# A change to a kernel

A Trainium2 kernel in raw Bass. Each change is traced through the code before it is run; then its result is given, and at the end why.

## The inputs

From the reference program:

~~~python
D_MODEL = 1024
BATCH = 1
SEQ = 512
DEPTH = 1
HEAD_DIM = 64
N_ATT_HEADS = (D_MODEL // 2) // HEAD_DIM
N_RWKV_HEADS = (D_MODEL // 2) // HEAD_DIM
ATT_W = N_ATT_HEADS * HEAD_DIM
RWKV_W = N_RWKV_HEADS * HEAD_DIM
MIX_W = ATT_W + RWKV_W
GRID_W = 64
WIN_H = 8
WIN_W = 16
ROWS_PER_BLOCK = 2
D_DECAY_LORA = 64
D_AAA_LORA = 64
D_GATE_LORA = 128
N_DIR = 2
SHIFT_W = 3 * RWKV_W + N_DIR * D_DECAY_LORA + N_DIR * D_AAA_LORA + D_GATE_LORA
IN_PROJ_W = 3 * ATT_W + SHIFT_W
N_EXPERTS = 32
TOP_K = 4
D_EXPERT = D_MODEL
SWIGLU_ALPHA = 1.702
SWIGLU_LIMIT = 7.0
EXPERT_BLOCK = 128
RMS_EPS = 1e-5
GN_EPS = 64e-5
kernel_name = "hybrid_na2d_birwkv7_moe_block"
_drawn_inputs = setup_inputs
def setup_inputs(seed: int = 0) -> dict:
    key = jax.random.key(seed)
    ks = jax.random.split(key, 32)
    L, D, C = DEPTH, D_MODEL, RWKV_W
    nrm = lambda k, s, sc: jax.random.normal(k, s, jnp.float32) * sc
    return {
        "x": nrm(ks[0], (BATCH, SEQ, D), 1.0),
        "norm1_w": 1.0 + nrm(ks[1], (L, D), 0.05),
        "w_in": nrm(ks[2], (L, D, IN_PROJ_W), D ** -0.5),
        "attn_rpb": nrm(ks[3], (L, N_ATT_HEADS, 2 * WIN_H - 1, 2 * WIN_W - 1), 0.1),
        "attn_norm_w": 1.0 + nrm(ks[4], (L, ATT_W), 0.05),
        "rwkv_mu_prev": jax.random.uniform(ks[5], (L, SHIFT_W), jnp.float32, 0.0, 0.5),
        "rwkv_mu_next": jax.random.uniform(ks[6], (L, SHIFT_W), jnp.float32, 0.0, 0.5),
        "rwkv_w0": nrm(ks[7], (L, N_DIR, C), 0.5),
        "rwkv_w2": nrm(ks[8], (L, N_DIR, D_DECAY_LORA, C), 0.1),
        "rwkv_a0": nrm(ks[9], (L, N_DIR, C), 0.5),
        "rwkv_a2": nrm(ks[10], (L, N_DIR, D_AAA_LORA, C), 0.1),
        "rwkv_g2": nrm(ks[11], (L, D_GATE_LORA, C), D_GATE_LORA ** -0.5),
        "rwkv_k_k": 0.85 + nrm(ks[12], (L, C), 0.05),
        "rwkv_k_a": 1.0 + nrm(ks[13], (L, C), 0.05),
        "rwkv_r_k": nrm(ks[14], (L, N_RWKV_HEADS, HEAD_DIM), 0.1),
        "rwkv_ln_w": 1.0 + nrm(ks[15], (L, C), 0.05),
        "rwkv_ln_b": nrm(ks[16], (L, C), 0.01),
        "w_o": nrm(ks[17], (L, MIX_W, D), MIX_W ** -0.5),
        "norm2_w": 1.0 + nrm(ks[18], (L, D), 0.05),
        "router_w": nrm(ks[19], (L, D, N_EXPERTS), D ** -0.5),
        "router_b": nrm(ks[20], (L, N_EXPERTS), 0.01),
        "expert_w_up": nrm(ks[21], (L, N_EXPERTS, D, 2 * D_EXPERT), D ** -0.5),
        "expert_b_up": nrm(ks[22], (L, N_EXPERTS, 2 * D_EXPERT), 0.01),
        "expert_w_down": nrm(ks[23], (L, N_EXPERTS, D_EXPERT, D), D_EXPERT ** -0.5),
        "expert_b_down": nrm(ks[24], (L, N_EXPERTS, D), 0.01),
        "final_norm_w": 1.0 + nrm(ks[25], (D,), 0.05),
    }
def setup_inputs(seed=0):
    import zlib
    import numpy as np
    out = dict(_drawn_inputs(seed))
    spreads = {}
    factors = {'rwkv_ln_b': 7.773, 'expert_b_up': 8.0, 'expert_b_down': 8.0}
    for name, (base, spread) in spreads.items():
        noise = np.random.default_rng([zlib.crc32(name.encode()), seed]).standard_normal(out[name].shape)
        drawn = base * np.exp(spread * noise) if base else spread * noise
        out[name] = __import__('jax').numpy.asarray(drawn.astype(out[name].dtype))
    for name, factor in factors.items():
        out[name] = (out[name] * factor).astype(out[name].dtype)
    return out
~~~

## The kernel

This version passes the check below. Parts that the changes do not touch are left out, as marked.

~~~python
from contextlib import ExitStack
import numpy as np
import concourse.bass as bass
from concourse import mybir
ALU = mybir.AluOpType
ACT = mybir.ActivationFunctionType
AX = mybir.AxisListType
F32 = mybir.dt.float32
F32R = mybir.dt.float32r
BF16 = mybir.dt.bfloat16
I32 = mybir.dt.int32
U32 = mybir.dt.uint32
P = 128
D = 1024
T = 512
NT = T // P
KD = D // P
HD = 64
NH = 8
C = NH * HD
NPAIR = NH // 2
GRID = 64
ROWS = T // GRID
WIN = 16
# ... lines 25 to 34 left out
ds = bass.ds
L = 64
NLEV = 6
NCK = T // L
ORDER = (8, 5, 6, 4, 7, 3, 2, 1, 0)
class Banks:
    def __init__(self, sem, name, psum, keys, banks=None):
        n = len(psum)
        self.psum = psum
        self.per = [0] * n
        self.at = {}
        for i, k in enumerate(keys):
            b = banks[i] if banks else i % n
            self.at[k] = (b, self.per[b])
            self.per[b] += 1
        assert len(self.at) == len(keys)
        self.filled = [sem(f"{name}_filled{b}") for b in range(n)]
        self.freed = [sem(f"{name}_freed{b}") for b in range(n)]
    def tile(self, key):
        return self.psum[self.at[key][0]]
    def fill_sem(self, key):
        return self.filled[self.at[key][0]]
    def free_sem(self, key):
        return self.freed[self.at[key][0]]
    def count(self, it, key):
        b, o = self.at[key]
        return it * self.per[b] + (o + 1)
    def before(self, it, key):
        return self.count(it, key)
    def after(self, it, key):
        b, o = self.at[key]
        return it * self.per[b] + (o + 2)
# ... lines 67 to 86 left out
    def __init__(self, eng, sem, it=0, per=0):
        self.eng, self.sem, self.base, self.n = eng, sem, it * per, 0
# ... lines 89 to 96 left out
        sem = phase_semaphores(nc, ctx, "proj")
        x, PTa, PT, ident, vec = (keep[k] for k in ("x", "PTa", "PTb", "ident", "vec"))
        KK, w2s, a2s, sg, aa, E3, kds, mid, Gn, QR, KD_, AD = (
            keep[k] for k in ("KK", "w2s", "a2s", "sg", "aa", "E3", "kds", "mid", "Gn", "QR", "KD", "AD"))
# ... lines 101 to 140 left out
        turned = sem("x_turned")
# ... lines 142 to 167 left out
        prodp = sem("ka_done")
        B = Banks(sem, "inproj", psum, [(h, j) for h in range(2) for j in range(3)])
# ... lines 170 to 450 left out
            def bonus():
                dve.wait_ge(prodp, 4)
                ch(dve.tensor_tensor(kds[:, :], kds[:, :], Ps, ALU.add))
                ch(dve.scalar_tensor_tensor(out=E3[:, :], in0=rr, scalar=vec[:, rows["r_k"][0]:rows["r_k"][0] + 1], in1=kds[:, :],
                                            op0=ALU.mult, op1=ALU.mult))
# ... lines 456 to 519 left out
            def bank(key):
                pe.wait_ge(Q.free_sem(key), Q.before(0, key))
                return Q.tile(key)
            def lora(what, w, src):
                dst = [bank(("L", what, z)) for z in range(2)]
                for z in range(2):
                    pe.matmul(dst[z][:, :], w[half[z], 0, :], PT[half[z], src, :], start=True, stop=True)\
                      .then_inc(Q.fill_sem(("L", what, z)), 1)
# ... lines 528 to 560 left out
QC = 16
KC = 2 * QC
# ... lines 563 to 568 left out
def trip_banks():
    keys, banks = [], []
    def use(key, bank):
        keys.append(key)
        banks.append(bank)
    for q in range(4):
# ... lines 575 to 590 stand in the diff
        for g in range(2):
            use(("Z", lv, g), 2 * g)
        if i >= 1:
            use(("aT", i - 1), 6)
        if i < NPAIR:
            use(("aS", i), 4 + i % 2)
        if i == 0:
            for hf in range(2):
                use(("vw", hf), 6 + hf)
        if lv < NLEV:
            for g in range(2):
# ... lines 602 to 608 stand in the diff
        use(("U1", g), 4 + g)
    for b in range(2):
        use(("V", b), 6 + b)
    for h in range(2):
        use(("A", h), h)
# ... lines 614 to 619 stand in the diff
def mixer(nc, psum, ext, keep):
    rows, nrows = vec_rows()
    with ExitStack() as ctx:
        sb = lambda name, shape, dt=F32: ctx.enter_context(nc.sbuf_tensor("mixer_" + name, shape, dt))
        sem = phase_semaphores(nc, ctx, "mixer")
        PA, PT, ident, vec, Y, att = (keep[k] for k in ("PTa", "PTb", "ident", "vec", "rk", "att"))
        banks = keep["psum"]
        R0, K0, V0, DW, DA, DG = 0, 4, 8, 12, 13, 14
        VN, coef = keep["VN"], keep["coef"]
        half = [slice(HD * h, HD * h + HD) for h in range(2)]
        SC = keep["x"][:, :, :].rearrange("p t d -> p (t d)").rearrange("p (n h k) -> p n h k", n=NCK, h=2)
        KK, w2s, a2s, sg, aa, E3, kds, mid, Gn, QR, KD, AD, consts = (
            keep[k] for k in ("KK", "w2s", "a2s", "sg", "aa", "E3", "kds", "mid", "Gn", "QR", "KD", "AD", "consts"))
        sc = sb("scores", [P, 2, 2, 2 * P])
        pT = sb("probs", [P, 2, 4, P])
        wide_v = sb("v_columns", [P, NPAIR, 2 * P])
        vw = sb("v_windows", [P, 2, C])
# ... lines 637 to 643 left out
        scmask = consts[:, 0:512]
        ntmask = consts[:, 512:768]
        lvmask = [consts[:, 768 + L * i:768 + L * i + L] for i in range(NLEV)]
        ident2 = consts[:, 768 + L * NLEV:768 + L * NLEV + L]
        at = 832 + L * NLEV
        headone = consts[:, at:at + 2]
# ... lines 650 to 656 left out
        nat = [[sb(f"nat{z}{a}", [P, NT, P]) for a in range(3)] for z in range(2)]
        NTm = sb("nt", [P, 2, 4, 2, L])
        X = [sb(f"x{g}", [P, 4, 2, L]) for g in range(2)]
# ... lines 660 to 669 left out
        tmp = E3
# ... lines 671 to 681 left out
        prod = sem("qr_done")
        prodp = sem("ka_done")
        csum = sem("coef_input_done")
        x1c = sem("x1_masked")
# ... lines 686 to 694 left out
        sa_done = sem("sa_done")
        st_filled = sem("state_filled")
# ... lines 697 to 702 stand in the diff
            return 4 * (u // 2) + u % 2, 4 * (u // 2) + u % 2 + 2
        def previous_trip(eng, it):
            for h in range(2):
                key = ("YS", h)
                eng.wait_ge(B.free_sem(key), B.after(it, key) - B.per[B.at[key][0]])
        block = ctx.enter_context(nc.Block())
        @block.sync
        def _(sp):
# ... lines 711 to 719 left out
            for k in range(NSTEP):
                table(k)
                if k % NPAIR == 2 and k // NPAIR + 2 < NPAIR:
                    it = k // NPAIR
                    key = ("L", "a", 1)
                    sp.wait_ge(B.fill_sem(key), B.count(it, key))
                    lora_parts(it + 2)
        @block.gpsimd
# ... lines 728 to 733 stand in the diff
                pool.wait_ge(rqd, 2 * m)
                pool.tensor_tensor(KD[z][:, :], (kds, Ps)[z][:, :], E3[:, :], ALU.mult).then_inc(prodp, 1)
                pool.tensor_tensor(AD[z][:, :], aa[:, z, :], E3[:, :], ALU.mult).then_inc(prodp, 1)
            def trip(it, nxt):
                previous_trip(pool, it)
                pool.tensor_copy(VS[:, :, :], VN[:, :, ds(P * it, P)]).then_inc(vsd, 1)
# ... lines 740 to 745 left out
            def v_columns(jt):
                if jt:
                    key = ("vw", 1)
                    pool.wait_ge(B.fill_sem(key), B.count(jt - 1, key))
# ... lines 750 to 752 left out
            def q_window(jt):
                if jt:
                    key = ("aS", NPAIR - 1)
                    pool.wait_ge(B.fill_sem(key), B.count(jt - 1, key))
# ... lines 757 to 764 left out
        def _(pe):
            def lora(Bk, i, m):
                if m >= 2:
                    pe.wait_ge(lora_in[m % 2], 32)
                for what, w, src in (("w", w2s, DW), ("a", a2s, DA)):
                    for z in range(2):
                        key = ("L", what, z)
                        pe.wait_ge(Bk.free_sem(key), Bk.before(i, key))
                        pe.matmul(Bk.tile(key)[:, :], w[half[z], m % 2, :], PT[half[z], src, :], start=True, stop=True)\
                          .then_inc(Bk.fill_sem(key), 1)
            def trip(it, nxt):
                def bank(key):
                    pe.wait_ge(B.free_sem(key), B.before(it, key))
                    return B.tile(key)
                def copied(key):
                    pe.wait_ge(B.free_sem(key), B.after(it, key))
                def done(ins, key):
                    ins.then_inc(B.fill_sem(key), 1)
# ... lines 783 to 800 left out
                def turn_probs(u):
                    key = ("aT", u)
                    pe.wait_ge(expd, 8 * it + 2 * u + 2)
                    dst = bank(key)
                    for n in range(2):
                        for hf in range(2):
# ... lines 807 to 812 stand in the diff
                    if u == 0:
                        for hf in range(2):
                            copied(("vw", hf))
# ... lines 816 to 828 stand in the diff
                    for n in (2 * q, 2 * q + 1):
                        for i, side in enumerate((AD, KD)):
                            for b in range(2):
                                for h in range(2):
                                    z, c = stream_of(n, b)
                                    col = 4 * L * (n % 2) + 2 * L * i
                                    last[h] = pe.matmul(dst[h][half[b], col:col + 2 * L], side[z][half[h], L * c:L * c + L],
# ... lines 836 to 842 stand in the diff
                            for h in range(2):
                                z, c = stream_of(n, b)
                                col = 2 * L * (n % 4) + L * b
# ... lines 846 to 867 stand in the diff
                            copied(("Z", lv, g))
                        dst = bank(("T", lv, g))
                        for n in range(4):
# ... lines 871 to 893 stand in the diff
                                    ins = pe.matmul(banks[half[b], 2 * g + h, L * n:L * n + L], NTm[half[h], g, n, b, :],
                                                    XT[g][half[h], n, b, :], start=True, stop=True)
                                    if n == 3 and b == 1:
# ... lines 897 to 902 stand in the diff
                        for n in range(4):
                            for h in range(2):
                                for b in range(2):
                                    col = 2 * L * n + L * h
                                    ins = pe.matmul(dst[half[b], col:col + L], W1[g][half[b], n, h, :], X[g][half[b], n, h, :],
# ... lines 908 to 918 left out
                for g in range(2):
                    dst = bank(("U", g))
                    for n in range(4 * g, 4 * g + 4):
                        for h in range(2):
                            for b in range(2):
                                z, c = stream_of(n, b)
                                col = 2 * L * (n % 4) + L * h
# ... lines 926 to 934 stand in the diff
                    for h in range(2):
                        for b in range(2):
                            z, c = stream_of(n, b)
                            last[b] = pe.matmul(dst[b][half[h], L * n:L * n + L], nat[z][1][half[b], c // 2, half[h]],
# ... lines 939 to 941 left out
                for g in range(2):
# ... lines 943 to 945 left out
                    for n in range(4):
                        for h in range(2):
                            for b in range(2):
                                col = 2 * L * n + L * h
                                ins = pe.matmul(dst[half[b], col:col + L], X[g][half[b], n, h, :], U0[g][half[b], n, h, :],
# ... lines 951 to 957 stand in the diff
                    for h in range(2):
                        for b in range(2):
                            z, c = stream_of(n, b)
                            last[b] = pe.matmul(dst[b][half[h], L * n:L * n + L], nat[z][0][half[b], c // 2, half[h]],
                                                X[n // 4][half[b], n % 4, h, :], start=True, stop=True)
# ... lines 963 to 969 stand in the diff
                YB = bank(("Y",))
                open_y = [True, True]
                open_s = [[True, True], [True, True]]
                def own_values(n):
                    for h in range(2):
                        for b in range(2):
                            z, c = stream_of(n, b)
                            col = 2 * L * (c // 2) + L * h
# ... lines 978 to 980 left out
                def own_corrections(n):
                    for h in range(2):
                        for b in range(2):
                            z, c = stream_of(n, b)
                            col = 2 * L * (c // 2) + L * h
# ... lines 986 to 988 left out
                def from_state(n):
                    for b in range(2):
                        for h in range(2):
                            z, c = stream_of(n, b)
                            col = L * (c // 2)
                            ins = pe.matmul(B.tile(("YS", h))[half[b], col:col + L], RQ[z][half[h], L * c:L * c + L],
                                            S[half[h], n, z, :], start=open_s[h][b], stop=(n == NCK - 1))
# ... lines 996 to 1001 stand in the diff
                        copied(("U1", 1))
                    else:
                        if n == 1:
                            for h in range(2):
                                bank(("YS", h))
                        pe.wait_ge(st_done, NS * it + n)
                        for b in range(2):
                            for h in range(2):
                                z, c = stream_of(n, b)
                                ins = pe.matmul(A[h][half[b], L * n:L * n + L], WT[half[h], b, n, :], S[half[h], n, z, :],
                                                start=True, stop=True)
# ... lines 1013 to 1018 stand in the diff
                        for h in range(2):
                            for b in range(2):
                                z, c = stream_of(n, b)
                                ins = pe.matmul(SB[b][half[h], L * n:L * n + L], nat[z][2][half[b], c // 2, half[h]],
                                                SA[half[b], n, h, :], start=True, stop=True)
                                if h == 1:
                                    ins.then_inc(st_filled, 1)
                    ins = own_corrections(n)
                    if n == NCK - 1:
# ... lines 1028 to 1033 stand in the diff
        def _(act):
            def sigmoids(Bk, i, m):
                for what, dst, row in (("w", sg, "w0"), ("a", aa, "a0")):
                    for z in range(2):
                        key = ("L", what, z)
                        act.wait_ge(Bk.fill_sem(key), Bk.count(i, key))
                        act.activation(dst[:, z, :], Bk.tile(key)[:, :], ACT.Sigmoid,
                                       bias=vec[:, ds(rows[row][0] + 4 * z + m, 1)]).then_inc(Bk.free_sem(key), 1)
            def exps(m, z):
                act.wait_ge(dd, 3 * (2 * (m - 1) + z) + 3)
                if m - 1 + z:
                    act.wait_ge(prodp, 4 * (m - 1) + 2 * z)
                act.activation(E3[:, :], D1[:, :], ACT.Exp, scale=KAPPA).then_inc(ed, 1)
                act.activation(D2[:, :], D2[:, :], ACT.Exp, scale=-KAPPA).then_inc(ed, 1)
                act.activation(D1[:, :], D1[:, :], ACT.Exp, scale=-KAPPA).then_inc(ed, 1)
                act.activation(Gn[:, z, 0:NS], mid[:, z, NCK:NCK + NS], ACT.Exp, scale=-KAPPA).then_inc(gd, 1)
            def trip(it, nxt):
                def take(dst, key, src=None):
                    act.wait_ge(B.fill_sem(key), B.count(it, key))
                    act.activation(dst, B.tile(key)[:, :] if src is None else src, ACT.Copy).then_inc(B.free_sem(key), 1)
                def soft(u):
                    act.wait_ge(maxd, NPAIR * it + u + 1)
                    for n in range(2):
                        act.activation(sc[:, u % 2, n, :], sc[:, u % 2, n, :], ACT.Exp, bias=nmax[:, u, n:n + 1],
# ... lines 1058 to 1070 stand in the diff
                for z in range(2):
                    act.activation(RQ[z][:, :], QR[z][:, 1, :], ACT.Copy).then_inc(rqd, 1)
                for g in range(2):
# ... lines 1074 to 1079 stand in the diff
                    if i:
                        for g in range(2):
                            take(flat(XT[g]), ("T", lv - 1, g))
# ... lines 1083 to 1087 left out
                for g in range(2):
                    take(flat(U0[g][:, :, :, :]), ("U", g))
                for g in range(2):
# ... lines 1091 to 1097 stand in the diff
                        if t >= 2:
                            act.wait_ge(asq, t - 1)
                        act.activation(pT[:, t % 2, :, :].rearrange("p q k -> p (q k)"), att[:, t, :], ACT.Square,
                                       accum_out=keep["att_ss"][:, t:t + 1]).then_inc(asq, 1)
                    act.activation(warm[:, :], rec[:, 0, 0:1], ACT.Sqrt)
                take(Y[:, :, ds(P * it, P)], ("Y",), B.tile(("Y",)).rearrange("p (i k) -> p i k", i=NT))
# ... lines 1104 to 1106 left out
        def _(dve):
            q8 = lambda ap: ap.rearrange("p (c t) -> p c t", t=L)
            def prepare(step, ch, Bk, i, m):
# ... lines 1110 to 1112 left out
                z, part = divmod(step, 4)
# ... lines 1114 to 1116 left out
                if step == 8:
                    dve.wait_ge(prodp, 4 * m)
                    ch(dve.tensor_tensor(kds[:, :], kds[:, :], Ps[:, :], ALU.add))
                    dve.scalar_tensor_tensor(out=tmp[:, :], in0=rr, scalar=vec[:, ds(rows["r_k"][0] + m, 1)], in1=kds[:, :],
                                             op0=ALU.mult, op1=ALU.mult).then_inc(csum, 1)
                    assert ch.n == PREP, ch.n
                elif part == 0:
                    for what in "wa":
                        key = ("L", what, z)
                        dve.wait_ge(Bk.free_sem(key), Bk.after(i, key))
                    if m > 1 and z == 0:
                        dve.wait_ge(prodp, 4 * (m - 1))
# ... lines 1129 to 1145 left out
                elif part == 2:
# ... lines 1147 to 1149 left out
                    dve.sem_inc(kready, 1)
                else:
                    dve.wait_ge(ed, 3 * (2 * (m - 1) + z) + 3)
                    dve.wait_ge(rqd, 2 * m)
                    dve.tensor_tensor(QR[z][:, 0, :], kk, D2[:, :], ALU.mult).then_inc(prod, 1)
                    dve.tensor_tensor(QR[z][:, 1, :], rr, D1[:, :], ALU.mult).then_inc(prod, 1)
                    dve.wait_ge(prod, 2 * (2 * (m - 1) + z) + 2)
            def trip(it, nxt):
# ... lines 1158 to 1162 left out
                def biased(u):
                    key = ("aS", u)
                    k = NPAIR * it + u
                    dve.wait_ge(B.fill_sem(key), B.count(it, key))
# ... lines 1167 to 1170 left out
                    dve.wait_ge(B.free_sem(key), B.after(it, key))
                    dve.tensor_reduce(nmax[:, u, :], sc[:, u % 2, :, :], AX.X, ALU.max, negate=True).then_inc(maxd, 1)
                def weighted(u):
                    key = ("aO", u)
                    dve.wait_ge(expd, 8 * it + 2 * u + 2)
                    dve.reciprocal(rec[:, u, :], sums[:, u, :]).then_inc(rcd, 1)
                    dve.wait_ge(rcd, NPAIR * it + u + 1)
                    dve.wait_ge(B.fill_sem(key), B.count(it, key))
                    dst = att[:, it, :].rearrange("p (h d) -> p h d", h=NH)[:, heads(u)[0]:heads(u)[1] + 1:2, :]
# ... lines 1180 to 1212 stand in the diff
                        dve.tensor_tensor(W1[g][:, :, :, :].rearrange("p n h t -> p h n t"),
                                          banks[:, 2 * g:2 * g + 2, 0:4 * L].rearrange("p h (n t) -> p h n t", t=L),
                                          lvmask[i + 1].unsqueeze(1).unsqueeze(1).to_broadcast([P, 2, 4, L]), ALU.mult)\
# ... lines 1216 to 1219 left out
                    for g in range(2):
                        key = ("Z", lv, g)
                        dve.wait_ge(B.fill_sem(key), B.count(it, key))
                        x = X[g][:, :, :, :].rearrange("p n h t -> p (n h t)")
                        dve.tensor_tensor(x, x, B.tile(key)[:, :], ALU.add).then_inc(B.free_sem(key), 1)
                    if i < NPAIR:
# ... lines 1226 to 1232 stand in the diff
                    dve.wait_ge(B.fill_sem(key), B.count(it, key))
                    for odd in range(2):
# ... lines 1235 to 1240 left out
                    dve.sem_inc(B.free_sem(key), 1)
                prep(8)
                for g in range(2):
                    dve.wait_ge(B.free_sem(("U1", g)), B.after(it, ("U1", g)))
                for n in range(NCK):
                    if n:
                        dve.wait_ge(sa_filled, 2 * (NS * it + n))
                        col = slice(L * n, L * n + L)
                        dve.tensor_tensor(SA[:, n, :, :], SA[:, n, :, :], banks[:, 0:2, col], ALU.add).then_inc(sa_done, 1)
# ... lines 1250 to 1260 left out
                    for z in range(2):
                        b = n % 2 if z == 0 else 1 - n % 2
                        ins = dve.scalar_tensor_tensor(out=S[:, n + 1, z, :], in0=B.tile(("S", b))[:, L * n:L * n + L],
                                                       scalar=G[:, z, n:n + 1], in1=decayed[:, z, :],
# ... lines 1265 to 1270 stand in the diff
                    dve.sem_inc(B.free_sem(key), 1)
                dve.wait_ge(B.free_sem(("Y",)), B.after(it, ("Y",)))
                for h in range(2):
                    key = ("YS", h)
                    dve.wait_ge(B.fill_sem(key), B.count(it, key))
# ... lines 1276 to 1286 left out
def load_slot(sp, ext, raw, sem, r, part, e, kp):
    for k2 in range(2):
        dst = raw[:, r, D * k2:D * k2 + D]
        rows = slice(256 * kp + P * k2, 256 * kp + P * k2 + P)
        if part < 2:
            src = ext["expert_w_up"][ds(e, 1), rows, :].rearrange("a p (g h c) -> p (a g) h c", g=2, h=2)
            sp.dma_start(dst.rearrange("p (g c) -> p g c", g=2), src[:, :, part, :]).then_inc(sem, 16)
        else:
            src = ext["expert_w_down"][ds(e, 1), rows, :].rearrange("a p c -> p (a c)")
            sp.dma_start(dst, src).then_inc(sem, 16)
def mix_router_banks():
    keys, banks = [], []
    def use(key, bank):
        keys.append(key)
        banks.append(bank)
# ... lines 1302 to 1323 left out
        sem = phase_semaphores(nc, ctx, "mix")
        x, ident, vec, att, Y, VN, coef = (keep[k] for k in ("x", "ident", "vec", "att", "rk", "VN", "coef"))
# ... lines 1326 to 1401 left out
        B = Banks(sem, "mixr", psum, *mix_router_banks())
# ... lines 1403 to 1475 left out
            def bank(key):
                pe.wait_ge(B.free_sem(key), B.before(0, key))
                return B.tile(key)
# ... lines 1479 to 1820 left out
    return Banks(sem, name, psum, keys, [EXPERT_BANKS[k[1]] for k in keys])
def experts(nc, psum, ext, keep, hn_dram, acc_dram, bias_dram, out):
    PAIRS = E // 2
    with ExitStack() as ctx:
        sb = lambda name, shape, dt=F32: ctx.enter_context(nc.sbuf_tensor("moe_" + name, shape, dt))
        sem = phase_semaphores(nc, ctx, "moe")
        ident = keep["ident"]
# ... lines 1828 to 1903 left out
        def load_block(sp, n, e, nxt, have=4, upto=64):
# ... lines 1905 to 1919 left out
        def slot_matmuls(pe, n, j, B, it, keys, s_hi, s_lo, k0, finish=()):
# ... lines 1921 to 2343 left out
        def _(dve):
# ... lines 2345 to 2357 left out
            def scale(t):
# ... lines 2359 to 2372 left out
def rwkv_constants():
    s, t = np.arange(P)[:, None] % L, np.arange(L)[None, :]
    low = np.arange(P)[:, None] < L
    per_z = []
# ... lines 2377 to 2382 stand in the diff
    out.append(1.0 * (s == t))
    full = np.arange(P)
    out.append(1.0 * (full[:, None] // HD == np.arange(2)[None, :]))
    return np.concatenate(out, axis=1).astype(np.float32)
def attention_bias(rpb):
    wide = np.pad(rpb, ((0, 0), (0, 0), (KC, KC)))
    out = np.full((NT, NPAIR, ROWS, QC, 2, ROWS, KC), -1e30, np.float32)
    for jt in range(NT):
        for r in range(ROWS):
            for c in range(QC):
                col = QC * jt + c
                keys = min(max(col - WIN // 2, 0), GRID - WIN) - window(jt)
                first = window(jt) + keys - col + WIN - 1 + KC
                part = wide[:, ROWS - 1 - r:2 * ROWS - 1 - r, first:first + WIN]
# ... lines 2397 to 2408 left out
    for part in range(3):
# ... lines 2410 to 2413 left out
def build(nc, ext, out):
    nrows = vec_rows()[1]
    with ExitStack() as ctx:
# ... lines 2417 to 2420 left out
        banks = ctx.enter_context(nc.psum_tensor("bank", [P, 8, 512], F32))
        psum = [banks[:, i, :] for i in range(8)]
        keep = {"psum": banks, "x": sb("x", [P, NT, D]), "ident": sb("ident", [P, P]), "vec": sb("vec", [P, nrows]),
                "coef": sb("bonus_coef", [P, NT, NH]), "att_ss": sb("att_sumsq", [P, NT]), "w_raw": sb("w_raw", [P, RAW, 2 * D])}
# ... lines 2425 to 2466 left out
def kernel(**inputs):
# ... lines 2468 to 2471 left out
    for name, a in lay_out({k: np.asarray(v) for k, v in inputs.items()}).items():
        arrays[f"in_{name}"] = a
        ext[name] = nc.dram_tensor(f"in_{name}", a.shape, mybir.dt.from_np(a.dtype), kind="ExternalInput").ap()
# ... lines 2475 to 2478 left out
~~~

## The check

Each version is built for the chip and then run in the instruction-level simulator with its race detector on. The run must end, and the outputs must be finite and agree with the reference within bounds. A version can fail by a data race, a semaphore race, a deadlock, NaN or inf, wrong values, a read of memory that it has not written, or a refusal by the build. The simulator fills memory that was never written with NaN and refuses most reads of bytes that still belong to an earlier tile.

## Change 1, to the kernel above

~~~diff
--- before.py
+++ after.py
@@ -575,16 +575,13 @@
         for h in range(2):
             use(("X", q, h), 2 * q + h)
     for g in range(2):
-        use(("NT", g), g)
-    for z in range(2):
-        for a in range(3):
-            use(("N", z, a), 2 + 3 * z + a)
-    use(("K",), 2)
-    for g in range(2):
+        use(("NT", g), 2 * g)
         use(("T", 1, g), 2 * g + 1)
     for i, what in enumerate("wa"):
         for z in range(2):
             use(("L", what, z), 4 + 2 * i + z)
+    for z in range(2):
+        use(("N", z, 2), 6 + z)
     for i, lv in enumerate(range(2, NLEV + 1)):
         if i >= 2:
             use(("aO", i - 2), 7)
@@ -602,7 +599,6 @@
                 use(("T", lv, g), 2 * g + 1)
     for g in range(2):
         use(("U", g), g)
-    use(("aO", NPAIR - 1), 7)
     for b in range(2):
         use(("KV", b), 2 + b)
     for g in range(2):
@@ -614,6 +610,11 @@
     for b in range(2):
         use(("S", b), 2 + b)
     use(("Y",), 4)
+    use(("K",), 5)
+    use(("aO", NPAIR - 1), 5)
+    for a in range(2):
+        for z in range(2):
+            use(("N", z, a), 5)
     for h in range(2):
         use(("YS", h), 6 + h)
     return keys, banks
@@ -697,6 +698,8 @@
         st_done = sem("state_done")
         sdd = sem("state_decayed_done")
         B = Banks(sem, "trip", psum, *trip_banks())
+        first_keys = [("N", z, a) for a in range(2) for z in range(2)] + [("K",)]
+        B0 = Banks(sem, "first", psum, first_keys, list(range(len(first_keys))))
         NS = NCK - 1
         LV = NLEV - 1
         def heads(u):
@@ -728,6 +731,7 @@
         def _(pool):
             for b in range(8):
                 pool.sem_inc(B.freed[b], 1)
+                pool.sem_inc(B0.freed[b], 1)
             def key_products(m, z):
                 pool.wait_ge(kready, 2 * (m - 1) + z + 1)
                 pool.wait_ge(ed, 3 * (2 * (m - 1) + z) + 3)
@@ -807,6 +811,10 @@
                             q = 2 * n + hf
                             ins = pe.transpose(dst[:, P * q:P * q + P], sc[:, u % 2, n, P * hf:P * hf + P], ident[:, :])
                     done(ins, key)
+                def value_part(u, dst, n, hf):
+                    col = HD * heads(u)[n]
+                    return pe.matmul(dst[:, HD * n:HD * n + HD], pT[:, u % 2, 2 * n + hf, :],
+                                     vw[:, hf, col:col + HD], start=(hf == 0), stop=(hf == 1))
                 def values(u):
                     key = ("aO", u)
                     copied(("aT", u))
@@ -816,13 +824,39 @@
                     dst = bank(key)
                     for n in range(2):
                         for hf in range(2):
-                            col = HD * heads(u)[n]
-                            ins = pe.matmul(dst[:, HD * n:HD * n + HD], pT[:, u % 2, 2 * n + hf, :],
-                                            vw[:, hf, col:col + HD], start=(hf == 0), stop=(hf == 1))
+                            ins = value_part(u, dst, n, hf)
                     done(ins, key)
+                def turn_prepared(m, z, a, dst, parts):
+                    for i in parts:
+                        t = slice(P * i, P * i + P)
+                        src = (QR[z][:, 0, t], KD[z][:, t], AD[z][:, t])[a]
+                        ins = pe.transpose(dst[:, t], src, ident[:, :])
+                    return ins
+                def bonus(dst, parts):
+                    for i in parts:
+                        ins = pe.matmul(dst[:, 2 * i:2 * i + 2], tmp[:, P * i:P * i + P], headone, start=True, stop=True)
+                    return ins
+                def turned(z, a):
+                    key = ("N", z, a)
+                    if a == 2:
+                        copied(key)
+                    elif it:
+                        pe.wait_ge(B.free_sem(key), B.after(it - 1, key))
+                    else:
+                        pe.wait_ge(B0.free_sem(key), B0.after(0, key))
                 if it:
                     pe.wait_ge(prod, 4 * it)
                     pe.wait_ge(prodp, 4 * it)
+                else:
+                    for key in first_keys:
+                        pe.wait_ge(B0.free_sem(key), B0.before(0, key))
+                        if key[0] == "N":
+                            ins = turn_prepared(0, key[1], key[2], B0.tile(key), range(NT))
+                        else:
+                            ins = bonus(B0.tile(key), range(NT))
+                        ins.then_inc(B0.fill_sem(key), 1)
+                    for key in first_keys:
+                        pe.wait_ge(B0.free_sem(key), B0.after(0, key))
                 for q in range(4):
                     dst = [bank(("X", q, h)) for h in range(2)]
                     last = [None, None]
@@ -836,7 +870,7 @@
                                                         QR[z][half[h], :, L * c:L * c + L], start=True, stop=True)
                     for h in range(2):
                         done(last[h], ("X", q, h))
-                for g in range(2):
+                def transposed_products(g):
                     dst = bank(("NT", g))
                     for n in range(4 * g, 4 * g + 4):
                         for b in range(2):
@@ -846,22 +880,8 @@
                                 ins = pe.matmul(dst[half[h], col:col + L], AD[z][half[h], L * c:L * c + L],
                                                 QR[z][half[h], 0, L * c:L * c + L], start=True, stop=True)
                     done(ins, ("NT", g))
-                for z in range(2):
-                    for a in range(3):
-                        dst = bank(("N", z, a))
-                        for i in range(NT):
-                            t = slice(P * i, P * i + P)
-                            src = (QR[z][:, 0, t], KD[z][:, t], AD[z][:, t])[a]
-                            ins = pe.transpose(dst[:, t], src, ident[:, :])
-                        done(ins, ("N", z, a))
-                if it:
-                    pe.wait_ge(csum, it)
-                dst = bank(("K",))
-                for i in range(NT):
-                    ins = pe.matmul(dst[:, 2 * i:2 * i + 2], tmp[:, P * i:P * i + P], headone, start=True, stop=True)
-                done(ins, ("K",))
-                def turn(lv):
-                    for g in range(2):
+                def turn(lv, gs=(0, 1)):
+                    for g in gs:
                         if lv == 1:
                             pe.wait_ge(x1, 2 * it + g + 1)
                         else:
@@ -871,23 +891,27 @@
                             ins = pe.transpose(dst[:, P * n:P * n + P], X[g][:, n, :, :].rearrange("p h t -> p (h t)"),
                                                ident[:, :])
                         done(ins, ("T", lv, g))
-                turn(1)
-                if nxt:
-                    lora(B, it, it + 1)
-                else:
-                    for what in "wa":
-                        for z in range(2):
-                            key = ("L", what, z)
-                            bank(key)
-                            pe.sem_inc(B.fill_sem(key), 1)
-                            pe.sem_inc(B.free_sem(key), 1)
+                for g in range(2):
+                    transposed_products(g)
+                    turn(1, (g,))
+                def lora_and_decay_keys():
+                    if nxt:
+                        lora(B, it, it + 1)
+                    else:
+                        for what in "wa":
+                            for z in range(2):
+                                key = ("L", what, z)
+                                bank(key)
+                                pe.sem_inc(B.fill_sem(key), 1)
+                                pe.sem_inc(B.free_sem(key), 1)
+                    for z in range(2):
+                        key = ("N", z, 2)
+                        done(turn_prepared(it, z, 2, bank(key), range(NT)), key)
                 for i, lv in enumerate(range(2, NLEV + 1)):
                     for g in range(2):
                         copied(("T", lv - 1, g))
                         if i == 0:
                             copied(("NT", g))
-                            if g == 1:
-                                copied(("K",))
                         for n in range(4):
                             for b in range(2):
                                 for h in range(2):
@@ -897,6 +921,8 @@
                                         ins.then_inc(wf[g], 1)
                         if g == 0 and i >= 2:
                             values(i - 2)
+                    if i == 0:
+                        lora_and_decay_keys()
                     for g in range(2):
                         pe.wait_ge(w1d[g], LV * it + i + 1)
                         dst = bank(("Z", lv, g))
@@ -926,9 +952,8 @@
                                 ins = pe.matmul(dst[half[b], col:col + L], SC[half[b], n, h, 2 * L:3 * L],
                                                 VS[half[b], c // 2, half[h]], start=True, stop=True)
                     done(ins, ("U", g))
-                values(NPAIR - 1)
                 for z in range(2):
-                    copied(("N", z, 1))
+                    turned(z, 1)
                 dst = [bank(("KV", b)) for b in range(2)]
                 last = [None, None]
                 for n in range(NCK):
@@ -951,7 +976,7 @@
                                                 start=True, stop=True)
                     done(ins, ("U1", g))
                 for z in range(2):
-                    copied(("N", z, 0))
+                    turned(z, 0)
                 dst = [bank(("V", b)) for b in range(2)]
                 last = [None, None]
                 for n in range(NCK):
@@ -963,7 +988,7 @@
                 for b in range(2):
                     done(last[b], ("V", b))
                 for z in range(2):
-                    copied(("N", z, 2))
+                    turned(z, 2)
                 pe.wait_ge(rqd, 2 * it + 2)
                 A = [bank(("A", h)) for h in range(2)]
                 SB = [bank(("S", b)) for b in range(2)]
@@ -996,6 +1021,39 @@
                             open_s[h][b] = False
                             if n == NCK - 1 and b == 1:
                                 done(ins, ("YS", h))
+                def between(n, part):
+                    if n <= 1 and nxt:
+                        key = ("K",)
+                        if n == 0 and part == 0:
+                            pe.wait_ge(csum, it + 1)
+                            bank(key)
+                        ins = bonus(B.tile(key), (2 * n + part,))
+                        if n == 1 and part == 1:
+                            done(ins, key)
+                    elif n == 0 and part == 0:
+                        key = ("K",)
+                        bank(key)
+                        pe.sem_inc(B.fill_sem(key), 1)
+                        pe.sem_inc(B.free_sem(key), 1)
+                    if n in (2, 3):
+                        key = ("aO", NPAIR - 1)
+                        if n == 2 and part == 0:
+                            copied(("aT", NPAIR - 1))
+                            bank(key)
+                        ins = value_part(NPAIR - 1, B.tile(key), n - 2, part)
+                        if n == 3 and part == 1:
+                            done(ins, key)
+                    if n >= 4 and nxt:
+                        a, z = divmod(n - 4, 2)
+                        key = ("N", z, a)
+                        if part == 0:
+                            if n == 4:
+                                pe.wait_ge(prod, 4 * it + 4)
+                                pe.wait_ge(prodp, 4 * it + 4)
+                            bank(key)
+                        ins = turn_prepared(it + 1, z, a, B.tile(key), (2 * part, 2 * part + 1))
+                        if part == 1:
+                            done(ins, key)
                 for n in range(NCK):
                     if n == 0:
                         copied(("U1", 0))
@@ -1013,6 +1071,7 @@
                                 if b == 1:
                                     ins.then_inc(sa_filled, 1)
                     own_values(n)
+                    between(n, 0)
                     if n:
                         pe.wait_ge(sa_done, NS * it + n)
                     if n < NCK - 1:
@@ -1028,6 +1087,7 @@
                         done(ins, ("Y",))
                     if n:
                         from_state(n)
+                    between(n, 1)
             for it in range(NPAIR):
                 trip(it, it < NPAIR - 1)
         @block.scalar
@@ -1058,13 +1118,21 @@
                                        accum_out=sums[:, u, n:n + 1]).then_inc(expd, 1)
                 flat = lambda ap: ap.rearrange("p n h t -> p (n h t)")
                 previous_trip(act, it)
-                for z in range(2):
-                    for a in range(3):
-                        key = ("N", z, a)
-                        act.wait_ge(B.fill_sem(key), B.count(it, key))
-                        act.activation(nat[z][a][:, :, :].rearrange("p c t -> p (c t)"), B.tile(key)[:, :], ACT.Copy,
-                                       scale=-1.0 if a == 2 else 1.0).then_inc(B.free_sem(key), 1)
-                take(coef[:, :, ds(2 * it, 2)], ("K",), B.tile(("K",))[:, 0:8].rearrange("p (t h) -> p t h", h=2))
+                def take_turned(Bk, i, z, a):
+                    key = ("N", z, a)
+                    act.wait_ge(Bk.fill_sem(key), Bk.count(i, key))
+                    act.activation(nat[z][a][:, :, :].rearrange("p c t -> p (c t)"), Bk.tile(key)[:, :], ACT.Copy,
+                                   scale=-1.0 if a == 2 else 1.0).then_inc(Bk.free_sem(key), 1)
+                def take_bonus(Bk, i, m):
+                    key = ("K",)
+                    act.wait_ge(Bk.fill_sem(key), Bk.count(i, key))
+                    act.activation(coef[:, :, ds(2 * m, 2)], Bk.tile(key)[:, 0:8].rearrange("p (t h) -> p t h", h=2),
+                                   ACT.Copy).then_inc(Bk.free_sem(key), 1)
+                if it == 0:
+                    for a in range(2):
+                        for z in range(2):
+                            take_turned(B0, 0, z, a)
+                    take_bonus(B0, 0, 0)
                 if it:
                     act.wait_ge(gd, 2 * it)
                 act.activation(G[:, :, 0:NS], Gn[:, :, 0:NS], ACT.Copy).then_inc(gcd, 1)
@@ -1074,6 +1142,8 @@
                     take(flat(XT[g]), ("T", 1, g))
                 if nxt:
                     sigmoids(B, it, it + 1)
+                for z in range(2):
+                    take_turned(B, it, z, 2)
                 for hf in range(2):
                     take(vw[:, hf, :], ("vw", hf))
                 for i, lv in enumerate(range(2, NLEV + 1)):
@@ -1091,7 +1161,12 @@
                     take(flat(SA[:, 4 * g:4 * g + 4, :, :]), ("U1", g))
                 for b in range(2):
                     take(WT[:, b, :, :].rearrange("p n t -> p (n t)"), ("V", b))
-                if not nxt:
+                if nxt:
+                    take_bonus(B, it, it + 1)
+                    for a in range(2):
+                        for z in range(2):
+                            take_turned(B, it, z, a)
+                else:
                     key = ("aO", NPAIR - 1)
                     act.wait_ge(B.free_sem(key), B.after(it, key))
                     for t in range(NT):
@@ -1180,33 +1255,43 @@
                     dve.tensor_tensor(dst, B.tile(key)[:, 0:P].rearrange("p (h d) -> p h d", h=2),
                                       rec[:, u, :].unsqueeze(2).to_broadcast([P, 2, HD]), ALU.mult)\
                        .then_inc(B.free_sem(key), 1)
-                for q in range(4):
+                wide = lambda ap: ap.unsqueeze(1).to_broadcast([P, 8, L])
+                pairs = lambda ap: ap.rearrange("p (n k) -> p n k", n=2)
+                def first_level(q):
                     for h in range(2):
                         key = ("X", q, h)
                         dve.wait_ge(B.fill_sem(key), B.count(it, key))
-                        dve.tensor_tensor(SC[:, 2 * q:2 * q + 2, h, :], B.tile(key).rearrange("p (n k) -> p n k", n=2),
-                                          scmask.rearrange("p (n k) -> p n k", n=2), ALU.mult).then_inc(B.free_sem(key), 1)
-                wide = lambda ap: ap.unsqueeze(1).to_broadcast([P, 8, L])
-                for g in range(2):
-                    for q in (2 * g, 2 * g + 1):
-                        for h in range(2):
-                            key = ("X", q, h)
-                            dve.wait_ge(B.free_sem(key), B.after(it, key))
-                    aq = SC[:, 4 * g:4 * g + 4, :, :].rearrange("p n h t -> p (n h) t")[:, :, 0:L]
-                    dve.tensor_tensor(X[g][:, :, :, :].rearrange("p n h t -> p (n h) t"), aq, wide(lvmask[0]), ALU.mult)\
-                       .then_inc(x1c, 1)
-                for g in range(2):
+                        dve.tensor_tensor(X[q // 2][:, 2 * (q % 2):2 * (q % 2) + 2, h, :], pairs(B.tile(key))[:, :, 0:L],
+                                          pairs(scmask)[:, :, 0:L], ALU.mult).then_inc(x1c, 1)
+                def with_identity(g):
                     x = X[g][:, :, :, :].rearrange("p n h t -> p (n h) t")
-                    dve.wait_ge(x1c, 2 * it + g + 1)
+                    dve.wait_ge(x1c, 8 * it + 4 * g + 4)
                     dve.tensor_tensor(x, x, wide(ident2), ALU.add).then_inc(x1, 1)
-                for g in range(2):
+                def other_scores(q):
+                    for h in range(2):
+                        key = ("X", q, h)
+                        dve.tensor_tensor(SC[:, 2 * q:2 * q + 2, h, L:4 * L], pairs(B.tile(key))[:, :, L:4 * L],
+                                          pairs(scmask)[:, :, L:4 * L], ALU.mult).then_inc(B.free_sem(key), 1)
+                def transposed_masked(g):
                     key = ("NT", g)
                     dve.wait_ge(B.fill_sem(key), B.count(it, key))
                     dve.tensor_tensor(NTm[:, g, :, :, :].rearrange("p (n q) b t -> p n (q b t)", q=2),
                                       B.tile(key).rearrange("p (n k) -> p n k", n=2),
                                       ntmask.unsqueeze(1).to_broadcast([P, 2, 4 * L]), ALU.mult).then_inc(B.free_sem(key), 1)
-                before_add = [(0,), (2,), (3,), (5,), ()]
-                after_add = [(1,), (), (4,), (6,), ()]
+                first_level(0)
+                first_level(1)
+                first_level(2)
+                with_identity(0)
+                first_level(3)
+                with_identity(1)
+                other_scores(0)
+                other_scores(1)
+                transposed_masked(0)
+                other_scores(2)
+                transposed_masked(1)
+                other_scores(3)
+                before_add = [(), (2,), (3,), (5,), ()]
+                after_add = [(0, 1), (), (4,), (6,), ()]
                 for i, lv in enumerate(range(2, NLEV + 1)):
                     for g in range(2):
                         dve.wait_ge(wf[g], 2 * (LV * it + i) + 2)
@@ -1226,7 +1311,6 @@
                         biased(i)
                     prep(*after_add[i])
                 prep(7)
-                weighted(NPAIR - 1)
                 dve.wait_ge(gcd, it + 1)
                 for b in range(2):
                     key = ("KV", b)
@@ -1265,6 +1349,8 @@
                                                        op0=ALU.mult, op1=ALU.add)
                     ins.then_inc(st_done, 1)
                     dve.wait_ge(st_done, NS * it + n + 1)
+                    if n == 4:
+                        weighted(NPAIR - 1)
                 dve.wait_ge(sa_done, NS * it + NS)
                 for key in (("A", 0), ("A", 1), ("S", 0), ("S", 1)):
                     dve.sem_inc(B.fill_sem(key), 1)
@@ -2377,6 +2463,8 @@
     for before, upto in ((s < t, s <= t), (s > t, s >= t)):
         per_z.append(np.concatenate([-1.0 * before, -1.0 * upto, 1.0 * before, 1.0 * upto], axis=1))
     out = [np.where(low, per_z[0], per_z[1]), np.where(low, per_z[1], per_z[0])]
+    for pattern in out:
+        pattern[:, 0:L] *= (s >> 1 == t >> 1) & (s != t)
     out += [per_z[stream_of(n, b)[0]][:, 0:L] for n in range(2) for b in range(2)]
     for lv in range(1, NLEV + 1):
         out.append(1.0 * ((s >> lv == t >> lv) & (s >> (lv - 1) != t >> (lv - 1))))
~~~

### Trace

1. The diff in order:
- `trip_banks`: NT(g) goes to bank 2g and T(1,g) to 2g+1. N(z,2) goes to 6+z. K, aO3 and N(z,0/1) go to the end of bank 5.
- `first_keys`/`B0`: 16 new semaphores over physical banks 0..4. Pool gives each `B0.freed` an initial 1.
- PE: `value_part`, `turn_prepared`, `bonus`, `turned`; a trip 0 prologue on B0; `transposed_products(g)` paired with `turn(1,(g,))`; `lora_and_decay_keys` after the first W1 products.
- PE: `values(3)` is dropped. `copied` becomes `turned`. `between(n, part)` is added to the state chain.
- ACT: `take_turned` and `take_bonus`, with N(z,2) after the sigmoids and K, N(z,0/1) after the V takes.
- DVE: the first level is masked straight into X, `x1c` counts 8 per trip, prep(0) moves behind the first add, and `weighted(3)` moves to `n == 4` in the chain.
- `rwkv_constants`: columns 0:L of both score patterns are narrowed.

2. Mask. Is the first level still the same matrix? Formerly it was product × pattern × `lvmask[0]`, with `lvmask[0] = (s >> 1 == t >> 1) & (s != t)`. The pattern is now multiplied by exactly that. `np.where` returned fresh arrays, so `per_z` and the NT masks keep their values. `pairs(scmask)[:, :, 0:L]` is [128,2,64], as is the X slice. Same values result.

3. `x1c`. Four q times two h give 8 per trip, all from DVE. `with_identity(0)` waits 8it+4 (q=0,1) and `with_identity(1)` waits 8it+8. These match the X[0] and X[1] writes.

4. Head of the trip, possible cycle? PE fills all eight X banks first. NT(0) in bank 0 waits for X(0,0) to be freed by `other_scores(0)`. T(1,0) in bank 1 waits for X(0,1) and `x1` ≥ 2it+1. DVE reaches `other_scores(0)` and `(1)` needing only X fills, then `transposed_masked(0)` needs NT(0), which PE issued before T(1,0). NT(1) in bank 2 and T(1,1) in bank 3 need `other_scores(1)`, already ahead of `transposed_masked(1)`. It proceeds. The W1 products write banks 2g and 2g+1, whose last users NT(g) and T(1,g) are both waited for with `copied`.

5. AD lifetime. N(z,2) is now read after the lora matmuls, and `rqd` no longer covers it. Can Pool overwrite AD early? Pool waits on `kready`, raised in prep(2), which stands in `before_add[1]` behind the wait for `wf[g]` of i=1. PE issues those products after the N(z,2) transposes, and the Trainium skill's page "TensorE: Matmul & The Clock Gate" states that matmuls start and complete in program order. AD is safe.

6. B0. `before(0)`=1 is met by Pool's increment and `after(0)`=2 by ACT's. PE waits for all five before the first X, so banks 0..4 are not shared. In trip 0 `previous_trip` asks for freed ≥ 1 on banks 6 and 7, which Pool supplies.

7. Preparation counts. `prod` reaches 4(it+1) and `prodp` 4(it+1) by the end of the preps, and `between` waits for 4it+4 on both. `csum` it+1 comes from prep(8). KD, QR and tmp hold the next pair's data by then.

8. Bank 5 in order: X(2,1) o=0, L(w,1) o=1, aS1 o=2, aS3 o=3, U1(1) o=4, K o=5, aO3 o=6, N(0,0) o=7, N(1,0) o=8, N(0,1) o=9, N(1,1) o=10; per=11. `before(0, N(0,0))` = 8: Pool's initial 1 plus seven releases, aO3's included.

9. Chain, trip 0, K and aO3:
- n=0: `between(0,0)` waits csum 1 and takes K's bank (needs U1(1) freed, which `copied(("U1", 1))` already asked for).
- n=1: `between(1,1)` fills K, and ACT frees it in `take_bonus`, giving freed[5] = 7.
- n=2: `bank(("aO", 3))` asks for 7, which is met.
- n=3: `between(3,1)` signals the aO3 fill.
PE passes to n=4.

10. Chain at n=4, PE: it waits `st_done` ≥ 4 (DVE iterations 0..3), issues the A matmuls with `sa_filled`, then `own_values(4)`, then `between(4, 0)`. With nxt true, `divmod(0,2)` gives N(0,0). The prod waits are met, then `bank(key)` waits freed[5] ≥ 8. Only after `between(n, 0)` stand `pe.wait_ge(sa_done, ...)` and the SB matmuls with `st_filled`.

11. Who supplies release 8? The aO3 release is the `then_inc(B.free_sem(key), 1)` in `weighted(NPAIR - 1)` on DVE. Its only call is now `if n == 4: weighted(NPAIR - 1)`, placed after
`ins.then_inc(st_done, 1)` and
`dve.wait_ge(st_done, NS * it + n + 1)`.
So DVE must first finish its own iteration 4 and reach `st_done` ≥ 5. That iteration's `scalar_tensor_tensor` reads `B.tile(("S", b))[:, L * n:L * n + L]` with n=4, columns 256..319, produced by PE's SB matmuls of n=4, which signal `st_filled`.

12. Does DVE really wait for those matmuls? The `st_filled` wait lies in the left-out lines 1250-1260. The consumed column is written by PE only at n=4, and `st_filled` is the signal PE attaches to it. The printed dataflow requires that wait, and the diff leaves the region alone.

13. Can another increment reach 8 early? Bank 5 releases before N(0,0) are 1 initial, X, L, aS1, aS3, U1 and K, total 7. ACT's next releases on bank 5 are for N itself, behind the N fill. DVE's only further one is aO3's. ACT waits for N(0,0)'s fill in `take_turned`, so it cannot help either. Pool's initial increment happens once.

14. Cycle: PE at `bank(("N", 0, 0))` waits for DVE's aO3 release. DVE waits for PE's SB matmuls of n=4, queued behind that wait. The engine queues issue in order, so neither moves. Trip 0 has nxt true, so it is met there whatever the timing. Trip 3 skips the N branch and would not be affected.

15. Remaining places. N order in `between` (n=4..7: a0z0, a0z1, a1z0, a1z1) matches bank order. nat[z][0/1] is rewritten only after N fills that follow the KV and V matmuls on PE. `between(7,1)` after YS reads KD[1], which Pool rewrites only after a later `kready`. No earlier fault appears.

16. Weighing: values, masks, lifetimes and bank sharing close. The wait cycle at chain step 4 of trip 0 follows from the counts and does not depend on schedule. The forecast is a hang in the first mixer trip, before any output is produced.

Verdict before the run: it deadlocks (chance of passing: 4 in 100).

### Result

The version deadlocked.

~~~text
DeadlockException: Deadlock detected!
simulate(): machine quiescent with 47 timeline(s) still parked — deadlock:
  core 0 I-1555: parked on SemWait { wait: SyncWait { sync_type: semaphore, id: 107, ant_name: Some("mixer_max_done"), wait_mode: sem_ge_imm, wait_value: Some(5), wait_reg: None }, receive_overhead_ns: 0 }
  core 0 I-1627: parked on SemWait { wait: SyncWait { sync_type: semaphore, id: 147, ant_name: Some("mixer_trip_freed6"), wait_mode: sem_ge_imm, wait_value: Some(11), wait_reg: None }, receive_overhead_ns: 8 }
  core 0 I-2573: parked on SemWait { wait: SyncWait { sync_type: semaphore, id: 146, ant_name: Some("mixer_trip_freed5"), wait_mode: sem_ge_imm, wait_value: Some(8), wait_reg: None }, receive_overhead_ns: 29 }
[cut]
~~~

## Trying a fix

Steps 8 to 14 found this: `mixer_trip_freed5` at 8 is the wait of `bank(("N", 0, 0))` in trip 0, for aO3's release behind `if n == 4`. The visible list is cut. `weighted(NPAIR - 1)` must precede DVE's iteration 4; `n == 3` is the first place after PE's aO3 fill.

~~~diff
--- before.py
+++ after.py
@@ -1350,5 +1350,5 @@
                     ins.then_inc(st_done, 1)
                     dve.wait_ge(st_done, NS * it + n + 1)
-                    if n == 4:
+                    if n == 3:
                         weighted(NPAIR - 1)
                 dve.wait_ge(sa_done, NS * it + NS)
~~~

PE fills aO3 in `between(3, 1)` without waiting for `st_done` 4, and DVE raises that count before `weighted(NPAIR - 1)`. Release 8 then comes before DVE needs PE's state products of n=4, so the cycle is open in every trip. No count or bank order changes. The remaining risk is a fault that the early hang hid: a race on a rewritten input such as `tmp`, `nat` or `QR`, or one in left-out lines. Chance of passing: 85 in 100.

The patched version passed the check.

The pass confirms that the early release opens the cycle and that no hidden fault stops the check; the patched version was not run on a chip. The patch cures the fault and gives up only the slot after the n=4 update. "must precede DVE's iteration 4" is too strict: the call could also stand in iteration 4, as long as it comes before the wait for PE's state products of n=4. That `st_filled` wait is in left-out lines; it has to come before the read of `B.tile(("S", b))`.

## Why change 1 failed

The deciding rule is count arithmetic on a shared bank plus in-order queues: a bank wait must not need a release that lies behind a result its own engine issues after that wait. Here both stand in step 4 of the chain. Before the change `values(NPAIR - 1)` and `weighted(NPAIR - 1)` both stood ahead of the chain, and N(0,0) was turned at the head of the trip. The Trainium skill's page "Debugging Trainium Hangs" names unsatisfiable semaphore waits as a cause of hangs, so a chip would hang as well (not run).

The trace in hindsight. The forecast before the run was right, by the right cause. Steps 8 to 14 decided it, and they hold. Step 12 rested on left-out lines for the `st_filled` wait; the pass after moving `weighted` supports it, though the printed part of the message does not name it. Step 5 also relied on left-out lines for where `before_add` is used. The patched version, which differs only in that condition, settles under the check the doubts closed in steps 2 to 7 and 15: masks, `x1c` counts, the head of the trip, AD lifetime and B0.

To carry over. When work on a shared PSUM bank is moved, count each bank wait to the release that completes it, and check that this release does not lie behind anything the waiting engine issues after the wait, in the same step or a later one, directly or through other engines.
